# A change to a kernel

A Trainium2 kernel in raw Bass. Each change is traced through the code before it is run; then its result is given, and at the end why.

## The inputs

From the reference program:

~~~python
D_MODEL = 1024
BATCH = 1
SEQ = 512
DEPTH = 2
CHUNK = 64
LN_EPS = 1e-5
GMLP_HEADS = 4
GMLP_WIDTH = D_MODEL
GMLP_HEAD_DIM = GMLP_WIDTH // GMLP_HEADS
GMLP_BLOCK = 128
POOL_WINDOWS = (2, 4, 8, 16)
POOL_GROUPS = len(POOL_WINDOWS)
POOL_WIDTH = D_MODEL
POOL_GROUP_DIM = POOL_WIDTH // POOL_GROUPS
EVEN_IN = 3 * GMLP_WIDTH + 2 * POOL_WIDTH
EVEN_MIX = GMLP_WIDTH + POOL_WIDTH
MLA_HEADS = 16
MLA_NOPE = 128
MLA_ROPE = 64
MLA_V = 128
MLA_Q_RANK = 256
MLA_KV_RANK = 128
MLA_WIDTH = MLA_HEADS * MLA_V
ODD_IN = MLA_Q_RANK + MLA_KV_RANK + MLA_ROPE + MLA_WIDTH
ROPE_THETA = 10000.0
Q_BLOCK = 128
ATTN_SCALE = (MLA_NOPE + MLA_ROPE) ** -0.5
DEEPNORM_ALPHA = (2.0 * DEPTH) ** 0.25
DEEPNORM_BETA = (8.0 * DEPTH) ** -0.25
N_EVEN = (DEPTH + 1) // 2
N_ODD = DEPTH // 2
D_MIX = D_MODEL
D_RET = D_MIX // 2
D_SB = D_MIX - D_RET
RET_HEADS = 4
RET_HEAD_DIM = D_RET // RET_HEADS
SB_HEADS = 8
SB_HEAD_DIM = D_SB // SB_HEADS
ROPE_BASE = 10000.0
EPS = 1e-6
ADA_SCALE = 0.2
def setup_inputs(seed=0):
    out = dict(first_inputs(seed))
    for name, value in second_inputs(seed + 1).items():
        if name != "x":
            out[name + "_2"] = value
    return out
def setup_inputs(seed=0):
    import zlib
    import numpy as np
    out = dict(_drawn_inputs(seed))
    spreads = {}
    factors = {'ada_b': 8.0,
     'gmlp_norm_g': 8.0,
     'gmlp_norm_b': 8.0,
     'gmlp_bs': 8.0,
     'pool_b': 8.0,
     'pool_scale': 4.383,
     'mla_q_norm_g': 8.0,
     'mla_kv_norm_g': 8.0,
     'norm_g_2': 8.0,
     'b_ada_2': 3.576,
     'final_g_2': 2.809}
    for name, (base, spread) in spreads.items():
        noise = np.random.default_rng([zlib.crc32(name.encode()), seed]).standard_normal(out[name].shape)
        drawn = base * np.exp(spread * noise) if base else spread * noise
        out[name] = __import__('jax').numpy.asarray(drawn.astype(out[name].dtype))
    for name, factor in factors.items():
        out[name] = (out[name] * factor).astype(out[name].dtype)
    return out
~~~

## The kernel

This version passes the check below. Parts that the changes do not touch are left out, as marked.

~~~python
from contextlib import ExitStack
import numpy as np
import concourse.bass as bass
from concourse import mybir
F32 = mybir.dt.float32
F32R = mybir.dt.float32r
I32 = mybir.dt.int32
ALU = mybir.AluOpType
ACT = mybir.ActivationFunctionType
AX = mybir.AxisListType
P = 128
D = 1024
S = 512
NB = S // P
DC = D // P
DEPTH = 4
HD = 256
GH = 4
WINDOWS = (2, 4, 8, 16)
PAD = 16
MH = 16
MLA_ROPE = 64
MLA_SCALE = (128 + 64) ** -0.5
ALPHA = (2.0 * 2) ** 0.25
RH = 4
SP_PAIRS = 4
TILE = 2048
HEAD_COLS = 1280
QUARTER = 512
SEC = 8
UNITS = 3 * DEPTH
MASKED = -1.0e30
INV_2PI = float(1.0 / (2.0 * np.pi))
HALF_PI = float(np.pi / 2)
PI_DOWN = 3.1415925
ROUND = 1.5 * 2.0 ** 23
TWO_PI_PARTS = (6.28125, 0.0019350051879882812, 3.0199159795e-07)
COL = {}
# ... lines 39 to 44 left out
NCOL = _n
MAT = {}
# ... lines 47 to 50 left out
NMAT = _m
def plan_steps():
# ... lines 53 to 59 left out
    def begin(cols=TILE):
        T = st["T"]
        st["T"] += 1
        steps.append(dict(op="tile", T=T, cols=cols))
        return T
    def chunk(kind, T, tmp=True, post=True, cast=False, val=False, **kw):
        C = st["C"]
# ... lines 67 to 86 left out
    def stat(width, eps, mean, lhs, count_bank, banks):
        d = dict(stat=st["stat"], width=width, eps=eps, mean=mean, lhs=lhs, count_bank=count_bank, banks=banks)
        st["stat"] += 1
        steps.append(dict(op="stat_cols", **d))
        return d
    def redux(u):
        d = chunk("redux", None, tmp=False, post=True, u=u)
        redux_chunk[u] = d["C"]
    def after_tile(T):
        if T % 8 == 0 and T >= 8 and T // 8 + 1 < UNITS:
            redux(T // 8 + 1)
        if T == first_out1:
            redux(6)
# ... lines 100 to 102 left out
    for h in range(GH):
        T = begin()
# ... lines 105 to 109 left out
    for kind in ("U", "Z", "ZB"):
        for i in range(4):
            T = begin()
# ... lines 113 to 118 left out
    def pool_mm(g):
        for e in range(2):
            chunk("Y", None, g=g, e=e, n=2 * g + e)
    for g in range(4):
        T = begin()
# ... lines 124 to 130 left out
    for n in range(DC):
        T = begin()
# ... lines 133 to 137 left out
    T = begin()
    chunk("QC", T, n=0, sub=0, tmp=False, post=False)
    chunk("QC", T, n=1, sub=1, tmp=False, post=False)
    T = begin()
# ... lines 142 to 145 left out
    for i in range(8):
        T = begin()
# ... lines 148 to 171 left out
    for n in range(DC):
        T = begin()
# ... lines 174 to 178 left out
    for l in (2, 3):
# ... lines 180 to 184 left out
        for u in range(9):
            a = u - 1
            if u < 8:
                T = begin()
            if a >= 0:
                steps.append(dict(op="att_scores", l=l, u=a, g=base + a))
            if u < 8:
# ... lines 192 to 198 left out
                T = begin()
# ... lines 200 to 217 left out
        for i in range(4):
            T = begin()
# ... lines 220 to 226 left out
def build(nc, wt, adat, colst, matst, rmatst, xt, pos, wst, bst, poolt, decayt, rot, out):
    steps, totals, tile_done, tmp_owner, redux_chunk, head_tile = plan_steps()
    NT = totals["T"]
    cols_of = {T: HEAD_COLS if head_tile <= T < head_tile + MH // 2 else TILE for T in range(NT)}
    with ExitStack() as ctx:
        def sem(name):
            return ctx.enter_context(nc.semaphore(name))
        at = [(nc.sbuf_base + 31) // 32 * 32]
        def place(name, shape, dt, offset=None):
            n = 4 * int(np.prod(shape[1:]))
            n = (n + 31) // 32 * 32
            if offset is None:
                offset = at[0]
                at[0] += n
            return nc.alloc_sbuf_tensor_at(name, shape, dt, offset=offset)
# ... lines 242 to 283 left out
        KB = 1024
# ... lines 285 to 305 left out
        kv_tok = place("kv_tok", [P, NB, P], F32, b + 12 * KB)
        kr_hi = place("kr_hi", [P, S], F32R, b + 14 * KB)
        kr_lo = place("kr_lo", [P, S], F32R, b + 16 * KB)
        cos1 = place("cos1", [P, S], F32, b + 18 * KB)
        sin1 = place("sin1", [P, S], F32, b + 20 * KB)
# ... lines 311 to 314 left out
        qr_hi = place("qr_hi", [P, S], F32R, b + 30 * KB)
        qr_lo = place("qr_lo", [P, S], F32R, b + 32 * KB)
# ... lines 317 to 322 left out
        pT = place("pT", [P, NB, S], F32, b + 34 * KB)
# ... lines 324 to 328 left out
        rope_t = place("rope_t", [P, S], F32, s_at)
        rope_y = place("rope_y", [P, S], F32, s_at + 2 * KB)
        qr_f = place("qr_f", [P, S], F32, s_at + 4 * KB)
# ... lines 332 to 351 left out
        bank = ctx.enter_context(nc.psum_tensor("bank", [P, 8, S], F32))
# ... lines 353 to 356 left out
        def col(name, i=0, n=1):
            return cols[:, COL[name] + i:COL[name] + i + n]
        def f(t):
            return t.bitcast(F32)
# ... lines 361 to 414 left out
        rsum_done = sem("rsum_done")
        p_done = sem("p_done")
        t_full = sem("t_full")
        t_taken = sem("t_taken")
        pv_full = sem("pv_full")
        ol_hi_done = sem("ol_hi_done")
        ol_lo_done = sem("ol_lo_done")
        o_full = sem("o_full")
        o_taken = sem("o_taken")
        mc_hi_done = sem("mc_hi_done")
        mc_lo_done = sem("mc_lo_done")
        qn_full = sem("qn_full")
        qn_hi_done = sem("qn_hi_done")
        qn_lo_done = sem("qn_lo_done")
        ql_full = sem("ql_full")
        ql_hi_done = sem("ql_hi_done")
        ql_lo_done = sem("ql_lo_done")
        qr_full = sem("qr_full")
        qr_taken = sem("qr_taken")
        qr_val = sem("qr_val")
        qr_hi_done = sem("qr_hi_done")
        qr_lo_done = sem("qr_lo_done")
        z_full = sem("z_full")
        z_abs = sem("z_abs")
        z_log = sem("z_log")
        sp_val = sem("sp_val")
        sp_hi_done = sem("sp_hi_done")
        sp_lo_done = sem("sp_lo_done")
        cum_full = sem("cum_full")
        a_exp = sem("a_exp")
        a_hi_done = sem("a_hi_done")
        a_lo_done = sem("a_lo_done")
# ... lines 447 to 452 left out
        ro_full = sem("ro_full")
        ro_taken = sem("ro_taken")
        rc_full = sem("rc_full")
        rsq_done = sem("rsq_done")
        m_hi_done = sem("m_hi_done")
        m_lo_done = sem("m_lo_done")
        in_order = {e: sem(f"{e}_in_order") for e in ("act", "dve", "pool")}
        block = ctx.enter_context(nc.Block())
        def tri(J):
            a = [(0, 0), (1, 0), (2, 0), (3, 0)]
            b = [(4, 0), (3, 128), (2, 256), (1, 384)]
            return a[J], b[J]
        RET_PLACE = [(0, 0), (1, 0), (2, 0), (1, 384)]
        def chain(eng, name):
            count = [0]
            def link(ins):
                count[0] += 1
                ins.then_inc(in_order[name], 1)
                eng.wait_ge(in_order[name], count[0])
            return link
        def wait_unit_scores(eng, g):
            if g >= 0:
                l, u = g // 8, g % 8
                if u < SP_PAIRS:
                    eng.wait_ge(z_full, SP_PAIRS * l + u + 1)
                else:
                    eng.wait_ge(rs_full, RH * l + u - SP_PAIRS + 1)
        def wait_unit_out(eng, g):
            if g >= 0:
                l, u = g // 8, g % 8
                if u < SP_PAIRS:
                    eng.wait_ge(ao_full, SP_PAIRS * l + u + 1)
                else:
                    eng.wait_ge(ro_full, RH * l + u - SP_PAIRS + 1)
        def wait_tile_done(eng, T):
            if T < 0:
                return
            kind, n = tile_done[T]
            eng.wait_ge(chunk_full if kind == "chunk" else o_full, n)
        def p_of(t, i):
            return (p_odd if t % 2 else p_even)[i][:]
        def splits_in(t):
            if t % 2 == 0 and t + 2 < MH:
                return head_tile + t // 2 + 1
            return head_tile + MH // 2 if t == MH - 1 else None
        def uv_at(j):
            return D + 2 * P * (j // 2 % 2)
        MIX_ORDER = [4, 5, 6, 7, 0, 1, 2, 3]
        T_BASE = {("ln", 1): 0, ("ln", 2): DC, ("h", 2): 2 * DC, ("h", 3): 3 * DC}
        RET_UNIT = [8 * (r // RH) + SP_PAIRS + r % RH for r in range(2 * RH)]
        HEAD_CHUNK = tile_done[head_tile - 1][1]
        stats = [d for d in steps if d["op"] == "stat_cols"]
        RET_INDEX = {d["stat"]: i for i, d in enumerate(d for d in stats if d["lhs"] == "ret2")}
        RET_STAT = {i: s for s, i in RET_INDEX.items()}
        STAT_SUMS = {d["stat"]: i + 1 for i, d in enumerate(d for d in stats if d["lhs"] in ("sums", "squares"))}
        H_BASE = {0: 0, 1: DC, 2: 2 * DC, 3: 3 * DC}
        kinds = [d for d in steps if d["op"] == "chunk"]
        Y_CHUNK = {d["g"]: d["C"] for d in kinds if d["kind"] == "Y" and d["e"] == 1}
        AG_CHUNK = {d["g"]: d["C"] for d in kinds if d["kind"] == "AG"}
        QC_CHUNK = min(d["C"] for d in kinds if d["kind"] == "QC")
        XB_LAST = max(d["C"] for d in kinds if d["kind"] == "XB")
        POST_VT_BEFORE = {}
        before = None
# ... lines 516 to 561 left out
        def _(pe):
            def mm3(dst, ah, al, bh, bl, start, stop):
                pe.matmul(dst, ah, bl, start=start, stop=False, skip_group_check=True)
                pe.matmul(dst, al, bh, start=False, stop=False, skip_group_check=True)
                return pe.matmul(dst, ah, bh, start=False, stop=stop, skip_group_check=True)
            h_seen = [0]
            def wait_h(l, k):
                if 8 * l + k + 1 > h_seen[0]:
                    h_seen[0] = 8 * l + k + 1
                    pe.wait_ge(h_lo_done, h_seen[0])
            layer = [0]
            def chunk(d):
# ... lines 574 to 602 left out
                elif kind in ("OUT0", "OUT1"):
                    for k in range(2 * DC):
                        w = slice(k * P, (k + 1) * P)
                        if kind == "OUT0":
                            if d["n"] == 0 and k == 0:
# ... lines 608 to 621 left out
                else:
                    order = MIX_ORDER if kind in ("OUT2", "OUT3") else range(DC)
                    for i, k in enumerate(order):
                        if kind in ("OUT2", "OUT3"):
                            if d["n"] == 0:
                                pe.wait_ge(m_lo_done, DC * (d["l"] - 2) + i + 1)
                        else:
                            wait_h(layer[0], k)
                        a = k * HD + d["sub"] * P
                        ins = mm3(dst, w_hi[T % 2][:, a:a + P], w_lo[T % 2][:, a:a + P],
                                  h_hi[:, k, :], h_lo[:, k, :], i == 0, i == DC - 1)
                ins.then_inc(chunk_full, 1)
            def head_qr(t):
                T = head_tile + t // 2
                pe.wait_ge(w_lo_done, T + 1)
                if t == 0:
                    pe.wait_ge(qk_lo, 4)
                else:
                    pe.wait_ge(ql_lo_done, t)
                for k in range(2):
                    w = slice(k * 384 + 2 * P, k * 384 + 3 * P)
                    ins = mm3(bank[:, 7, :], w_hi[T % 2][:, w], w_lo[T % 2][:, w],
                              qc_hi[:, k, :], qc_lo[:, k, :], k == 0, k == 1)
                ins.then_inc(qr_full, 1)
            def head_q(t):
                j, e = t // 2, t % 2
                T = head_tile + j
                if e == 0:
                    pe.wait_ge(qr_taken, j + 1)
                else:
                    pe.wait_ge(ql_lo_done, t)
                for k in range(2):
                    w = slice(k * 384 + e * P, k * 384 + (e + 1) * P)
                    ins = mm3(bank[:, 7, :], w_hi[T % 2][:, w], w_lo[T % 2][:, w],
                              qc_hi[:, k, :], qc_lo[:, k, :], k == 0, k == 1)
                ins.then_inc(qn_full, 1)
            def head_ql(t):
                T, e = head_tile + t // 2, t % 2
                pe.wait_ge(qn_lo_done, t + 1)
                w = slice(768 + e * P, 768 + (e + 1) * P)
                mm3(bank[:, 7, :], w_hi[T % 2][:, w], w_lo[T % 2][:, w], qn_hi[:], qn_lo[:],
                    True, True).then_inc(ql_full, 1)
            def head_scores(t, i):
                e = t % 2
                r = slice(64 * e, 64 * e + 64)
                if i == 0:
                    pe.wait_ge(ql_lo_done, t + 1)
                    pe.wait_ge(qr_lo_done, t // 2 + 1)
                if t >= 1:
                    pe.wait_ge(exp_done, NB * (t - 1) + i + 1)
                n = (i + 1) * P
                q = slice(i * P, (i + 1) * P)
                mm3(bank[:, i, 0:n], ql_hi[:, q], ql_lo[:, q], kv_hi[:, 0:n], kv_lo[:, 0:n], True, False)
                mm3(bank[:, i, 0:n], qr_hi[r, q], qr_lo[r, q], kr_hi[r, 0:n], kr_lo[r, 0:n],
                    False, True).then_inc(sc_full, 1)
            def head_turn(t):
                for i in range(NB):
                    g = NB * t + i
                    pe.wait_ge(p_done, g + 1)
                    if g >= 2:
                        pe.wait_ge(t_taken, g - 1)
                    for kb in range(i + 1):
                        ins = pe.transpose(bank[:, 4 + g % 2, kb * P:(kb + 1) * P],
                                           p_of(t, i)[:, kb * P:(kb + 1) * P], ident)
                    ins.then_inc(t_full, 1)
            def head_pv(t):
                pe.wait_ge(t_taken, NB * (t + 1))
                if t >= 1:
                    pe.wait_ge(o_taken, t)
                for kb in range(NB):
                    ins = pe.matmul(bank[:, 6, kb * P:S], kv_tok[:, kb, :], pT[:, kb, kb * P:S],
                                    start=kb == 0, stop=kb == NB - 1, skip_group_check=True)
                ins.then_inc(pv_full, 1)
            def head_o(t):
                j, e = t // 2, t % 2
                T = head_tile + j
                pe.wait_ge(ol_lo_done, t + 1)
                w = slice(uv_at(j) + e * P, uv_at(j) + (e + 1) * P)
                mm3(bank[:, 6, :], w_hi[T % 2][:, w], w_lo[T % 2][:, w], ol_hi[:], ol_lo[:],
                    True, True).then_inc(o_full, 1)
            for d in steps:
                op = d["op"]
                if op == "tile":
                    pe.wait_ge(w_lo_done, d["T"] + 1)
# ... lines 706 to 711 left out
                elif op == "spatial":
                    h = d["h"]
                    if h == 0:
                        pe.wait_ge(ws_done, 1)
                        pe.matmul(bank[:, 4, :], ones, ws[:].rearrange("p h t -> p (h t)"), start=True,
                                  stop=True).then_inc(rows_full, 1)
                        pe.wait_ge(rb_done, 1)
                    pe.wait_ge(post_done, post_of["V", 0, h, 1])
                    for j in range(2):
                        if h >= 1:
                            pe.wait_ge(sv_taken, 2 * (h - 1) + j + 1)
                        for b in range(NB):
                            ins = pe.matmul(bank[:, 4 + j, b * P:(b + 1) * P], vn[:, h % 2, b, j * P:(j + 1) * P],
                                            ws[:, h, :], start=True, stop=True)
                        ins.then_inc(sv_full, 1)
                elif op == "stat_cols":
# ... lines 728 to 836 left out
                elif op == "att_out":
# ... lines 838 to 849 left out
                    else:
                        r = RH * (l - 2) + u - SP_PAIRS
                        pe.wait_ge(ro_taken, r + 1)
                        if r >= 1:
                            pe.wait_ge(mixf_done, RET_UNIT[r - 1] + 1)
                        pe.matmul(bank[:, 6, :], center, stage[:, 0, :], start=True, stop=True).then_inc(rc_full, 1)
        @block.scalar
        def _(act):
            link = chain(act, "act")
            def split_tile(T):
                n = cols_of[T]
                act.wait_ge(w_landed[T % 2], 16 * (T // 2 + 1))
                j = T - head_tile
                if 2 <= j < MH // 2:
                    act.wait_ge(ql_full, 2 * (j - 1))
                    if j >= 4:
                        act.wait_ge(o_full, 2 * (j - 3))
                else:
                    wait_tile_done(act, T - 2)
                if n == TILE:
                    act.activation(w_hi[T % 2][:, 0:n], w_raw[T % 2][:, 0:n], ACT.Copy).then_inc(w_hi_done, 1)
                else:
                    u = uv_at(T - head_tile)
                    act.activation(w_hi[T % 2][:, u:u + 2 * P], w_raw[T % 2][:, D:D + 2 * P], ACT.Copy)
                    act.activation(w_hi[T % 2][:, 0:D], w_raw[T % 2][:, 0:D], ACT.Copy).then_inc(w_hi_done, 1)
            def chunk(d):
                kind, C, l = d["kind"], d["C"], d.get("l", 0)
# ... lines 877 to 938 left out
            act.wait_ge(const_in, 48)
            act.activation(rmats[:].rearrange("p a b -> p (a b)"), rmats_raw[:], ACT.Copy).then_inc(masks_done, 1)
            act.wait_ge(masks_done, 1)
            split_tile(0)
            v_count = 0
            for d in steps:
                op = d["op"]
                if op == "tile":
                    T = d["T"] + 1
# ... lines 948 to 982 left out
                elif op == "trig":
                    act.wait_ge(ang_done, 1)
                    act.activation(sin1[:], ang[:, 1, :], ACT.Sin, scale=col("inv", 1)).then_inc(trig_done, 1)
                    act.wait_ge(ang_done, 2)
                    act.activation(cos1[:], ang[:, 2, :], ACT.Sin).then_inc(trig_done, 1)
                elif op == "kv_transpose":
                    act.wait_ge(kvt_full, 1)
                    act.activation(kv_tok[:].rearrange("p b r -> p (b r)"), bank[:, 4, :],
                                   ACT.Copy).then_inc(kvt_taken, 1)
                elif op == "head":
                    t = d["h"]
                    here, ahead = 0 <= t < MH, t + 1 < MH
                    def exp(i):
                        g = NB * t + i
                        act.wait_ge(max_done, g + 1)
                        if t >= 1:
                            act.wait_ge(rsum_done, g - 3)
                        if t >= 2:
                            act.wait_ge(t_full, NB * (t - 2) + i + 1)
                        act.activation(p_of(t, i), bank[:, i, 0:(i + 1) * P], ACT.Exp, bias=neg_max[:, i:i + 1],
                                       accum_out=esum[:, i:i + 1]).then_inc(exp_done, 1)
                    if here:
                        exp(0)
                    if ahead and t % 2 == 1 or t == -1:
                        j = (t + 1) // 2
                        act.wait_ge(qr_full, j + 1)
                        if j >= 1:
                            act.wait_ge(qr_val, j)
                        act.activation(qr_f[:], bank[:, 7, :], ACT.Copy).then_inc(qr_taken, 1)
                    if here:
                        exp(1)
                    if ahead:
                        act.wait_ge(qn_full, t + 2)
                        if t >= 0:
                            act.wait_ge(ql_full, t + 1)
                        act.activation(qn_hi[:], bank[:, 7, :], ACT.Copy).then_inc(qn_hi_done, 1)
                    if here:
                        exp(2)
                    if ahead:
                        act.wait_ge(ql_full, t + 2)
                        if t >= 0:
                            act.wait_ge(sc_full, NB * (t + 1))
                        act.activation(ql_hi[:], bank[:, 7, :], ACT.Copy).then_inc(ql_hi_done, 1)
                    if here:
                        exp(3)
                    if ahead and t % 2 == 1 or t == -1:
                        act.wait_ge(qr_val, (t + 1) // 2 + 1)
                        act.activation(qr_hi[:], rope_y[:], ACT.Copy).then_inc(qr_hi_done, 1)
                    if 0 <= t - 1 < MH:
                        for i in range(NB):
                            g = NB * (t - 1) + i
                            act.wait_ge(t_full, g + 1)
                            if i == 0 and t >= 2:
                                act.wait_ge(pv_full, t - 1)
                            act.activation(pT[:, 0:i + 1, i * P:(i + 1) * P],
                                           bank[:, 4 + g % 2, 0:(i + 1) * P].rearrange("p (a b) -> p a b", b=P),
                                           ACT.Copy).then_inc(t_taken, 1)
                        act.wait_ge(pv_full, t)
                        if t >= 2:
                            act.wait_ge(o_full, t - 1)
                        act.activation(ol_hi[:], bank[:, 6, :], ACT.Copy).then_inc(ol_hi_done, 1)
                    if splits_in(t) is not None:
                        split_tile(splits_in(t))
                elif op == "att_scores" and d["u"] < SP_PAIRS:
                    s = SP_PAIRS * (d["l"] - 2) + d["u"]
                    nc.scalar.preload_act_table_set("natural_log_exp_and_others")
                    for i in range(6):
                        if i < 5:
                            if i in (1, 3):
                                act.wait_ge(z_abs, 2 * s + i // 2 + 1)
                            else:
                                act.wait_ge(z_full, s + 1)
                                link(act.activation(sp_f[:, i, :], bank[:, 2 + i, :], ACT.Abs))
                            link(act.activation(sp_f[:, i, :], sp_f[:, i, :], ACT.Exp, scale=-1.0))
                            act.activation(sp_f[:, i, :], sp_f[:, i, :], ACT.Ln,
                                           bias=1.0).then_inc(z_log, 1)
                        if i >= 1:
                            act.wait_ge(sp_val, 5 * s + i)
                            act.activation(sp_hi[:, i - 1, :], sp_f[:, i - 1, :],
                                           ACT.Copy).then_inc(sp_hi_done, 1)
                elif op == "att_scores":
                    r = RH * (d["l"] - 2) + d["u"] - SP_PAIRS
                    for i in range(3):
                        n = (S, S, 2 * P)[i]
                        act.wait_ge(rs_val, 3 * r + i + 1)
                        act.activation(sp_hi[:, i, 0:n], sp_f[:, i, 0:n], ACT.Copy).then_inc(rs_hi_done, 1)
                elif op == "att_mid":
                    u, l = d["u"], d["l"]
# ... lines 1071 to 1076 left out
                    else:
                        r = RH * (l - 2) + u - SP_PAIRS
                        act.wait_ge(ro_full, r + 1)
                        act.activation(stage[:, 0, :], bank[:, 5, :], ACT.Copy).then_inc(ro_taken, 1)
                elif op == "att_out" and d["u"] >= SP_PAIRS:
                    r = RH * (d["l"] - 2) + d["u"] - SP_PAIRS
# ... lines 1083 to 1085 left out
        def _(dve):
            link = chain(dve, "dve")
            def split_tile(T):
                n = cols_of[T]
                dve.wait_ge(w_hi_done, T + 1)
                if n == TILE:
                    dve.tensor_tensor(w_lo[T % 2][:, 0:n], w_raw[T % 2][:, 0:n], f(w_hi[T % 2][:, 0:n]),
                                      ALU.subtract).then_inc(w_lo_done, 1)
                else:
                    u = uv_at(T - head_tile)
                    dve.tensor_tensor(w_lo[T % 2][:, u:u + 2 * P], w_raw[T % 2][:, D:D + 2 * P],
                                      f(w_hi[T % 2][:, u:u + 2 * P]), ALU.subtract)
                    dve.tensor_tensor(w_lo[T % 2][:, 0:D], w_raw[T % 2][:, 0:D], f(w_hi[T % 2][:, 0:D]),
                                      ALU.subtract).then_inc(w_lo_done, 1)
            def ada_piece(q):
                u, k = q // SEC, q % SEC
                if q >= SEC * UNITS:
                    return
                if q < 2 * SEC:
                    dve.wait_ge(ada_first_landed[q], 16)
                    src = ada_first[:, q, :]
                else:
                    i = q - 2 * SEC
                    dve.wait_ge(ada_landed[i % 2], 16 * (i // 2 + 1))
                    src = ada_raw[:, i % 2, :]
                c = cond[:, 8 * (u // 6) + k:8 * (u // 6) + k + 1]
                if k == 0:
                    if u >= 2:
                        dve.wait_ge(chunk_full, redux_chunk[u - 2] + 1)
                    dve.tensor_scalar(acc[:, u % 2, :], src, c, None, ALU.mult).then_inc(ada_done, 1)
                else:
                    dve.wait_ge(ada_done, q)
                    dve.scalar_tensor_tensor(acc[:, u % 2, :], src, c, acc[:, u % 2, :], ALU.mult,
                                             ALU.add).then_inc(ada_done, 1)
            def rope(src, ct, sn, turned, res, half, signal, wait_before):
                for a in range(0, P, 2 * half):
                    x1, x2 = slice(a, a + half), slice(a + half, a + 2 * half)
                    dve.tensor_tensor(turned[x1, :], src[x2, :], sn[x2, :], ALU.mult)
                    ins = dve.tensor_tensor(turned[x2, :], src[x1, :], sn[x1, :], ALU.mult)
                link(ins)
                link(dve.tensor_tensor(res, src, ct, ALU.mult))
                dve.tensor_tensor(res, res, turned, ALU.add).then_inc(signal, 1)
# ... lines 1128 to 1218 left out
            def h_low(l, k):
                dve.wait_ge(h_hi_done, H_BASE[l] + k + 1)
                dve.wait_ge(h_v_done, H_BASE[l] + k + 1)
                dve.tensor_tensor(h_lo[:, k, :], tmp[:, 2 + k % 2, :], f(h_hi[:, k, :]),
                                  ALU.subtract).then_inc(h_lo_done, 1)
            def h_columns(l):
                shift, scale = mod[:, 24 * l:24 * l + 8], mod[:, 24 * l + 8:24 * l + 16]
# ... lines 1226 to 1239 left out
            def statistics(d):
                si, w = d["stat"], 1.0 / d["width"]
                dve.wait_ge(stc_done, si + 1)
                if d["mean"]:
# ... lines 1244 to 1246 left out
                    link(dve.tensor_tensor(st_var[:], st_sq[:], st_var[:], ALU.subtract))
                    dve.tensor_scalar(st_var[:], st_var[:], 0.0, None, ALU.max).then_inc(stv_done, 1)
                else:
                    dve.tensor_scalar(st_var[:], bank[:, 7, 0:NB], w, None, ALU.mult).then_inc(stv_done, 1)
# ... lines 1251 to 1256 left out
            def angles():
# ... lines 1258 to 1262 left out
                for dst, turn, more in ((a1, 0.0, 0.0), (a2, 0.25, HALF_PI)):
                    link(dve.tensor_scalar(rope_t[:], a0, INV_2PI, turn, ALU.mult, ALU.add))
                    link(dve.tensor_scalar(rope_t[:], rope_t[:], ROUND, None, ALU.add))
                    link(dve.tensor_scalar(rope_t[:], rope_t[:], ROUND, None, ALU.subtract))
                    link(dve.scalar_tensor_tensor(dst, rope_t[:], -TWO_PI_PARTS[0], a0, ALU.mult, ALU.add))
                    link(dve.scalar_tensor_tensor(dst, rope_t[:], -TWO_PI_PARTS[1], dst, ALU.mult, ALU.add))
                    link(dve.scalar_tensor_tensor(dst, rope_t[:], -TWO_PI_PARTS[2], dst, ALU.mult, ALU.add))
                    if more:
                        link(dve.tensor_scalar(dst, dst, more, None, ALU.add))
                    dve.tensor_scalar(dst, dst, PI_DOWN, -PI_DOWN, ALU.min, ALU.max).then_inc(ang_done, 1)
            def head_max(t, i):
                g = NB * t + i
                dve.wait_ge(sc_full, g + 1)
                link(dve.memset(bank[0:64, i, i * P + 64:(i + 1) * P], MASKED))
                if t >= 1:
                    dve.wait_ge(exp_done, g - 3)
                dve.tensor_reduce(neg_max[:, i:i + 1], bank[:, i, 0:(i + 1) * P], AX.X, ALU.max,
                                  negate=True).then_inc(max_done, 1)
            def head(t):
                here, ahead = 0 <= t < MH, t + 1 < MH
                pair = ahead and t % 2 == 1 or t == -1
                j = (t + 1) // 2
                if here:
                    head_max(t, 0)
                    head_max(t, 1)
                if 0 <= t - 2 < MH:
                    dve.wait_ge(o_full, t - 1)
                    dve.wait_ge(chunk_taken, HEAD_CHUNK)
                    dve.tensor_tensor(sz[:, t - 2, :], bank[:, 6, :], sz[:, t - 2, :],
                                      ALU.mult).then_inc(o_taken, 1)
                if ahead:
                    dve.wait_ge(qn_hi_done, t + 2)
                    dve.tensor_tensor(qn_lo[:], bank[:, 7, :], f(qn_hi[:]), ALU.subtract).then_inc(qn_lo_done, 1)
                if pair:
                    dve.wait_ge(qr_taken, j + 1)
                    rope(qr_f[:], cos1[:], sin1[:], rope_t[:], rope_y[:], 32, qr_val, None)
                if here:
                    head_max(t, 2)
                    head_max(t, 3)
                if ahead:
                    dve.wait_ge(ql_hi_done, t + 2)
                    dve.tensor_tensor(ql_lo[:], bank[:, 7, :], f(ql_hi[:]), ALU.subtract).then_inc(ql_lo_done, 1)
                if pair:
                    dve.wait_ge(qr_hi_done, j + 1)
                    dve.tensor_tensor(qr_lo[:], rope_y[:], f(qr_hi[:]), ALU.subtract).then_inc(qr_lo_done, 1)
                if here:
                    for i in range(NB):
                        g = NB * t + i
                        dve.wait_ge(exp_done, g + 1)
                        if t >= 1:
                            dve.wait_ge(p_done, g - 3)
                        dve.reciprocal(rsum[:, i:i + 1], esum[:, i:i + 1]).then_inc(rsum_done, 1)
                    for i in range(NB):
                        dve.wait_ge(rsum_done, NB * t + i + 1)
                        dve.tensor_scalar(p_of(t, i), p_of(t, i), rsum[:, i:i + 1], None,
                                          ALU.mult).then_inc(p_done, 1)
                if 0 <= t - 2 < MH:
                    dve.wait_ge(mc_hi_done, t - 1)
                    dve.tensor_tensor(mixc_lo[:, t - 2, :], sz[:, t - 2, :], f(mixc_hi[:, t - 2, :]),
                                      ALU.subtract).then_inc(mc_lo_done, 1)
                if 0 <= t - 1 < MH:
                    dve.wait_ge(ol_hi_done, t)
                    dve.tensor_tensor(ol_lo[:], bank[:, 6, :], f(ol_hi[:]), ALU.subtract).then_inc(ol_lo_done, 1)
                T = splits_in(t)
                if T is not None:
                    split_tile(T)
                    ada_piece(T - 1 + 2 * SEC)
            dve.wait_ge(cond_done, 1)
            for q in range(2 * SEC):
                ada_piece(q)
            for d in steps:
                op = d["op"]
                if op == "tile":
                    T = d["T"]
                    if T == 0:
                        split_tile(0)
                    if T + 1 < NT:
                        split_tile(T + 1)
                    ada_piece(T + 2 * SEC)
                elif op == "chunk":
# ... lines 1343 to 1368 left out
                elif op == "mixb_split":
                    for n in range(DC):
                        dve.wait_ge(mixb_hi_done, n + 1)
                        dve.tensor_tensor(mixb_lo[:, n, :], park[:, n, :], f(mixb_hi[:, n, :]),
                                          ALU.subtract).then_inc(mixb_lo_done, 1)
                elif op == "h" and d["l"] == 0:
                    h_columns(0)
# ... lines 1376 to 1387 left out
                elif op == "ln":
# ... lines 1389 to 1392 left out
                    for k in range(DC + 1):
                        if k < DC:
                            link(dve.tensor_tensor(x[:, k, :], x[:, k, :], bank[:, 6, :], ALU.mult))
                            dve.tensor_tensor(x[:, k, :], x[:, k, :], bank[:, 5, :], ALU.subtract).then_inc(h_t, 1)
                        if k >= 1 and l == 1:
                            h_low(1, k - 1)
# ... lines 1399 to 1410 left out
                elif op == "q_norm":
# ... lines 1412 to 1415 left out
                    for c in range(2):
                        dve.wait_ge(qk_hi, c + 1)
                        dve.tensor_tensor(qc_lo[:, c, :], qkv[:, c, :], f(qc_hi[:, c, :]),
                                          ALU.subtract).then_inc(qk_lo, 1)
                elif op == "kv_norm":
                    dve.wait_ge(stb_done, d["s"] + 1)
# ... lines 1422 to 1424 left out
                    dve.wait_ge(qk_hi, 3)
                    dve.tensor_tensor(kv_lo[:], kv_f[:], f(kv_hi[:]), ALU.subtract).then_inc(qk_lo, 1)
                elif op == "k_rope":
                    rope(qkv[:, 3, :], cos1[:], sin1[:], rope_t[:], rope_y[:], 32, qk_val, None)
                    dve.wait_ge(qk_hi, 4)
                    dve.tensor_tensor(kr_lo[:], rope_y[:], f(kr_hi[:]), ALU.subtract).then_inc(qk_lo, 1)
                elif op == "head":
                    head(d["h"])
                elif op == "att_scores" and d["u"] < SP_PAIRS:
                    s = SP_PAIRS * (d["l"] - 2) + d["u"]
                    dve.wait_ge(z_full, s + 1)
                    for i in range(7):
                        if i + 1 in (1, 3):
                            link(dve.tensor_scalar(sp_f[:, i + 1, :], bank[:, 3 + i, :], -1.0, None, ALU.mult))
                            dve.tensor_tensor(sp_f[:, i + 1, :], bank[:, 3 + i, :], sp_f[:, i + 1, :],
                                              ALU.max).then_inc(z_abs, 1)
                        if 1 <= i < 6:
                            dve.wait_ge(z_log, 5 * s + i)
                            dve.scalar_tensor_tensor(sp_f[:, i - 1, :], bank[:, 1 + i, :], 0.0,
                                                     sp_f[:, i - 1, :], ALU.max, ALU.add).then_inc(sp_val, 1)
                        if 2 <= i < 7:
                            dve.wait_ge(sp_hi_done, 5 * s + i - 1)
                            dve.tensor_tensor(sp_lo[:, i - 2, :], sp_f[:, i - 2, :],
                                              f(sp_hi[:, i - 2, :]), ALU.subtract).then_inc(sp_lo_done, 1)
                elif op == "att_scores":
                    r = RH * (d["l"] - 2) + d["u"] - SP_PAIRS
# ... lines 1451 to 1461 left out
                    for i in range(3):
                        n = (S, S, 2 * P)[i]
                        dve.wait_ge(rs_hi_done, 3 * r + i + 1)
                        dve.tensor_tensor(sp_lo[:, i, 0:n], sp_f[:, i, 0:n], f(sp_hi[:, i, 0:n]),
                                          ALU.subtract).then_inc(rs_lo_done, 1)
                elif op == "att_mid" and d["u"] < SP_PAIRS:
                    s = SP_PAIRS * (d["l"] - 2) + d["u"]
                    for i in range(5):
                        dve.wait_ge(a_hi_done, 5 * s + i + 1)
                        dve.tensor_tensor(sp_lo[:, i, :], sp_f[:, i, :], f(sp_hi[:, i, :]),
                                          ALU.subtract).then_inc(a_lo_done, 1)
                elif op == "att_out" and d["u"] < SP_PAIRS:
                    s = SP_PAIRS * (d["l"] - 2) + d["u"]
# ... lines 1475 to 1487 left out
                elif op == "mix_split":
                    l = d["l"]
                    for i, k in enumerate(MIX_ORDER):
                        dve.wait_ge(m_hi_done, DC * (l - 2) + i + 1)
                        dve.tensor_tensor(h_lo[:, k, :], mixf[:, k, :], f(h_hi[:, k, :]),
                                          ALU.subtract).then_inc(m_lo_done, 1)
                elif op == "final":
                    dve.wait_ge(stb_done, d["s"] + 1)
# ... lines 1496 to 1499 left out
        def _(pool):
            link = chain(pool, "pool")
            def cast(dst, src):
                return pool.tensor_scalar(dst, src, 1.0, None, ALU.mult)
# ... lines 1504 to 1518 left out
            for d in steps:
# ... lines 1520 to 1545 left out
                elif op == "h" and d["l"] == 0:
                    pool.wait_ge(cols_done, 1)
                    pool.wait_ge(const_in, 48)
                    for k in range(DC):
                        if k >= 2:
                            pool.wait_ge(h_lo_done, k - 1)
                        pool.tensor_scalar(tmp[:, 2 + k % 2, :], x[:, k, :], h_scale[:, 0, k:k + 1],
                                           h_shift[:, 0, k:k + 1], ALU.mult, ALU.add).then_inc(h_v_done, 1)
                elif op == "h" or op == "ln":
                    l = d["l"]
                    if op == "ln" and l == 2:
                        for k in range(DC):
                            pool.wait_ge(x_new, DC + k + 1)
                            sums(k, False, None)
                        continue
                    pool.wait_ge(cols_done, l + 1)
# ... lines 1562 to 1568 left out
                elif op == "q_norm":
                    for c in range(2):
                        pool.wait_ge(qk_val, c + 1)
                        cast(qc_hi[:, c, :], qkv[:, c, :]).then_inc(qk_hi, 1)
                elif op == "kv_norm":
                    pool.wait_ge(qk_val, 3)
                    cast(kv_hi[:], kv_f[:]).then_inc(qk_hi, 1)
                elif op == "k_rope":
                    pool.wait_ge(qk_val, 4)
                    cast(kr_hi[:], rope_y[:]).then_inc(qk_hi, 1)
                elif op == "head":
                    t = d["h"]
                    if 0 <= t - 2 < MH:
                        pool.wait_ge(o_taken, t - 1)
                        cast(mixc_hi[:, t - 2, :], sz[:, t - 2, :]).then_inc(mc_hi_done, 1)
                elif op == "mix_split":
                    l = d["l"]
                    pool.wait_ge(chunk_full, AG_CHUNK[8 * (l - 2) + 7] + 1)
                    for i, k in enumerate(MIX_ORDER):
                        pool.wait_ge(mixf_done, 8 * (l - 2) + i + 1)
                        cast(h_hi[:, k, :], mixf[:, k, :]).then_inc(m_hi_done, 1)
def kernel(x, c, positions, ada_w, ada_b, ln_g, ln_b, e_w_in, gmlp_norm_g, gmlp_norm_b, gmlp_ws, gmlp_bs,
           pool_w, pool_b, pool_scale, e_w_out, o_w_in, mla_q_norm_g, mla_kv_norm_g, mla_w_uq, mla_w_uk,
           mla_w_uv, o_w_out, c_2, norm_g_2, w_ada_2, b_ada_2, w_in_2, w_out_2, final_g_2):
    import concourse.bacc as bacc
    from concourse.bass_utils import run_bass_kernel_spmd as run
    A = np.asarray
    f32 = np.float32
    def rows(w):
        return A(w).reshape(-1, P, w.shape[-1]).transpose(1, 0, 2)
    tiles = []
    def add(t):
        t = t.reshape(P, -1)
        if t.shape[1] < TILE:
            t = np.concatenate([t, np.zeros((P, TILE - t.shape[1]), f32)], axis=1)
        tiles.append(t)
# ... lines 1605 to 1640 left out
    def col(v):
        return A(v).reshape(-1, P).T
    inv1 = (1.0 / (f32(10000.0) ** (np.arange(0, MLA_ROPE, 2, dtype=f32) / f32(MLA_ROPE)))).astype(f32)
    sign = np.tile(np.repeat(np.array([1.0, -1.0], f32), 32), 2)
    colst = np.concatenate([
        col(ada_b), col(b_ada_2), col(c), col(c_2), col(ln_g), col(ln_b), col(gmlp_norm_g), col(gmlp_norm_b),
        col(pool_b), col(pool_scale), col(mla_q_norm_g), col(mla_kv_norm_g), col(norm_g_2), col(final_g_2),
        np.tile(inv1, 4)[:, None], sign[:, None], np.full((P, 1), 1e-5, f32), np.full((P, 1), 1e-6, f32),
# ... lines 1649 to 1681 left out
    args = [nc.dram_tensor(k, v.shape, mybir.dt.from_np(v.dtype), kind="ExternalInput").ap()
            for k, v in arrays.items()]
    out = nc.dram_tensor("out", (P, DC, S), F32, kind="ExternalOutput").ap()
# ... lines 1685 to 1688 left out
~~~

## The check

Each version is built for the chip and then run in the instruction-level simulator with its race detector on. The run must end, and the outputs must be finite and agree with the reference within bounds. A version can fail by a data race, a semaphore race, a deadlock, NaN or inf, wrong values, a read of memory that it has not written, or a refusal by the build. The simulator fills memory that was never written with NaN and refuses most reads of bytes that still belong to an earlier tile.

## Change 1, to the kernel above

~~~diff
--- before.py
+++ after.py
@@ -431,6 +431,8 @@
         ql_lo_done = sem("ql_lo_done")
         qr_full = sem("qr_full")
         qr_taken = sem("qr_taken")
+        qr_cos = sem("qr_cos")
+        qr_turned = sem("qr_turned")
         qr_val = sem("qr_val")
         qr_hi_done = sem("qr_hi_done")
         qr_lo_done = sem("qr_lo_done")
@@ -462,6 +464,7 @@
             a = [(0, 0), (1, 0), (2, 0), (3, 0)]
             b = [(4, 0), (3, 128), (2, 256), (1, 384)]
             return a[J], b[J]
+        TURN_PLACE = [(4, 0), (4, P), (5, 0), (7, 0)]
         RET_PLACE = [(0, 0), (1, 0), (2, 0), (1, 384)]
         def chain(eng, name):
             count = [0]
@@ -637,7 +640,7 @@
                 if t == 0:
                     pe.wait_ge(qk_lo, 4)
                 else:
-                    pe.wait_ge(ql_lo_done, t)
+                    pe.wait_ge(t_taken, NB * (t - 1))
                 for k in range(2):
                     w = slice(k * 384 + 2 * P, k * 384 + 3 * P)
                     ins = mm3(bank[:, 7, :], w_hi[T % 2][:, w], w_lo[T % 2][:, w],
@@ -648,6 +651,8 @@
                 T = head_tile + j
                 if e == 0:
                     pe.wait_ge(qr_taken, j + 1)
+                elif t >= 2:
+                    pe.wait_ge(t_taken, NB * (t - 1))
                 else:
                     pe.wait_ge(ql_lo_done, t)
                 for k in range(2):
@@ -676,21 +681,28 @@
                     False, True).then_inc(sc_full, 1)
             def head_turn(t):
                 for i in range(NB):
-                    g = NB * t + i
-                    pe.wait_ge(p_done, g + 1)
-                    if g >= 2:
-                        pe.wait_ge(t_taken, g - 1)
+                    pe.wait_ge(p_done, NB * t + i + 1)
+                    if i == 0 and t >= 1:
+                        pe.wait_ge(t_taken, NB * t)
+                    if i == NB - 1:
+                        pe.wait_ge(ql_lo_done, min(t + 3, MH))
+                    bk, c0 = TURN_PLACE[i]
                     for kb in range(i + 1):
-                        ins = pe.transpose(bank[:, 4 + g % 2, kb * P:(kb + 1) * P],
+                        ins = pe.transpose(bank[:, bk, c0 + kb * P:c0 + (kb + 1) * P],
                                            p_of(t, i)[:, kb * P:(kb + 1) * P], ident)
                     ins.then_inc(t_full, 1)
             def head_pv(t):
-                pe.wait_ge(t_taken, NB * (t + 1))
                 if t >= 1:
                     pe.wait_ge(o_taken, t)
+                last = (NB - 1) * P
+                pe.wait_ge(t_taken, NB * t + NB - 1)
+                for kb in range(NB - 1):
+                    pe.matmul(bank[:, 6, kb * P:last], kv_tok[:, kb, :], pT[:, kb, kb * P:last],
+                              start=kb == 0, stop=False, skip_group_check=True)
+                pe.wait_ge(t_taken, NB * (t + 1))
                 for kb in range(NB):
-                    ins = pe.matmul(bank[:, 6, kb * P:S], kv_tok[:, kb, :], pT[:, kb, kb * P:S],
-                                    start=kb == 0, stop=kb == NB - 1, skip_group_check=True)
+                    ins = pe.matmul(bank[:, 6, last:S], kv_tok[:, kb, :], pT[:, kb, last:S],
+                                    start=False, stop=kb == NB - 1, skip_group_check=True)
                 ins.then_inc(pv_full, 1)
             def head_o(t):
                 j, e = t // 2, t % 2
@@ -1016,6 +1028,8 @@
                         if t >= 0:
                             act.wait_ge(ql_full, t + 1)
                         act.activation(qn_hi[:], bank[:, 7, :], ACT.Copy).then_inc(qn_hi_done, 1)
+                    if t < MH - 1 and splits_in(t) is not None:
+                        split_tile(splits_in(t))
                     if here:
                         exp(2)
                     if ahead:
@@ -1025,23 +1039,25 @@
                         act.activation(ql_hi[:], bank[:, 7, :], ACT.Copy).then_inc(ql_hi_done, 1)
                     if here:
                         exp(3)
+                    if 0 <= t - 1 < MH:
+                        for i in range(NB):
+                            g = NB * (t - 1) + i
+                            bk, c0 = TURN_PLACE[i]
+                            act.wait_ge(t_full, max(g + 1, NB * (t - 1) + 2))
+                            if i == 0 and t >= 2:
+                                act.wait_ge(pv_full, t - 1)
+                            act.activation(pT[:, 0:i + 1, i * P:(i + 1) * P],
+                                           bank[:, bk, c0:c0 + (i + 1) * P].rearrange("p (a b) -> p a b", b=P),
+                                           ACT.Copy).then_inc(t_taken, 1)
                     if ahead and t % 2 == 1 or t == -1:
                         act.wait_ge(qr_val, (t + 1) // 2 + 1)
                         act.activation(qr_hi[:], rope_y[:], ACT.Copy).then_inc(qr_hi_done, 1)
                     if 0 <= t - 1 < MH:
-                        for i in range(NB):
-                            g = NB * (t - 1) + i
-                            act.wait_ge(t_full, g + 1)
-                            if i == 0 and t >= 2:
-                                act.wait_ge(pv_full, t - 1)
-                            act.activation(pT[:, 0:i + 1, i * P:(i + 1) * P],
-                                           bank[:, 4 + g % 2, 0:(i + 1) * P].rearrange("p (a b) -> p a b", b=P),
-                                           ACT.Copy).then_inc(t_taken, 1)
                         act.wait_ge(pv_full, t)
                         if t >= 2:
                             act.wait_ge(o_full, t - 1)
                         act.activation(ol_hi[:], bank[:, 6, :], ACT.Copy).then_inc(ol_hi_done, 1)
-                    if splits_in(t) is not None:
+                    if t == MH - 1:
                         split_tile(splits_in(t))
                 elif op == "att_scores" and d["u"] < SP_PAIRS:
                     s = SP_PAIRS * (d["l"] - 2) + d["u"]
@@ -1295,16 +1311,16 @@
                     dve.tensor_tensor(qn_lo[:], bank[:, 7, :], f(qn_hi[:]), ALU.subtract).then_inc(qn_lo_done, 1)
                 if pair:
                     dve.wait_ge(qr_taken, j + 1)
-                    rope(qr_f[:], cos1[:], sin1[:], rope_t[:], rope_y[:], 32, qr_val, None)
+                    dve.tensor_tensor(rope_y[:], qr_f[:], cos1[:], ALU.mult).then_inc(qr_cos, 1)
+                T = splits_in(t)
+                if T is not None and t < MH - 1:
+                    split_tile(T)
                 if here:
                     head_max(t, 2)
                     head_max(t, 3)
                 if ahead:
                     dve.wait_ge(ql_hi_done, t + 2)
                     dve.tensor_tensor(ql_lo[:], bank[:, 7, :], f(ql_hi[:]), ALU.subtract).then_inc(ql_lo_done, 1)
-                if pair:
-                    dve.wait_ge(qr_hi_done, j + 1)
-                    dve.tensor_tensor(qr_lo[:], rope_y[:], f(qr_hi[:]), ALU.subtract).then_inc(qr_lo_done, 1)
                 if here:
                     for i in range(NB):
                         g = NB * t + i
@@ -1316,6 +1332,13 @@
                         dve.wait_ge(rsum_done, NB * t + i + 1)
                         dve.tensor_scalar(p_of(t, i), p_of(t, i), rsum[:, i:i + 1], None,
                                           ALU.mult).then_inc(p_done, 1)
+                if pair:
+                    dve.wait_ge(qr_cos, j + 1)
+                    dve.wait_ge(qr_turned, 4 * (j + 1))
+                    dve.tensor_tensor(rope_y[:], rope_y[:], rope_t[:], ALU.add).then_inc(qr_val, 1)
+                if pair:
+                    dve.wait_ge(qr_hi_done, j + 1)
+                    dve.tensor_tensor(qr_lo[:], rope_y[:], f(qr_hi[:]), ALU.subtract).then_inc(qr_lo_done, 1)
                 if 0 <= t - 2 < MH:
                     dve.wait_ge(mc_hi_done, t - 1)
                     dve.tensor_tensor(mixc_lo[:, t - 2, :], sz[:, t - 2, :], f(mixc_hi[:, t - 2, :]),
@@ -1323,9 +1346,9 @@
                 if 0 <= t - 1 < MH:
                     dve.wait_ge(ol_hi_done, t)
                     dve.tensor_tensor(ol_lo[:], bank[:, 6, :], f(ol_hi[:]), ALU.subtract).then_inc(ol_lo_done, 1)
-                T = splits_in(t)
                 if T is not None:
-                    split_tile(T)
+                    if t == MH - 1:
+                        split_tile(T)
                     ada_piece(T - 1 + 2 * SEC)
             dve.wait_ge(cond_done, 1)
             for q in range(2 * SEC):
@@ -1578,6 +1601,13 @@
                     cast(kr_hi[:], rope_y[:]).then_inc(qk_hi, 1)
                 elif op == "head":
                     t = d["h"]
+                    if t % 2 == 1 and t + 1 < MH or t == -1:
+                        j = (t + 1) // 2
+                        pool.wait_ge(qr_taken, j + 1)
+                        for i in range(4):
+                            to, of = slice(32 * i, 32 * i + 32), slice(32 * (i ^ 1), 32 * (i ^ 1) + 32)
+                            pool.tensor_tensor(rope_t[to, :], qr_f[of, :], sin1[of, :], ALU.mult).then_inc(qr_turned, 1)
+                            pool.wait_ge(qr_turned, 4 * j + i + 1)
                     if 0 <= t - 2 < MH:
                         pool.wait_ge(o_taken, t - 1)
                         cast(mixc_hi[:, t - 2, :], sz[:, t - 2, :]).then_inc(mc_hi_done, 1)
~~~

### Trace

1. The hunks in order.
 - Semaphores `qr_cos` and `qr_turned` are added.
 - `TURN_PLACE = [(4, 0), (4, P), (5, 0), (7, 0)]` gives PSUM places for the four transposed rows of a head.
 - `head_qr`: for t > 0 the wait on `ql_lo_done` t becomes `t_taken` NB*(t-1).
 - `head_q`: odd t >= 2 gets the same new wait; t = 1 keeps `ql_lo_done`.
 - `head_turn`: new banks 4, 5 and 7; a wait on `t_taken` NB*t at i = 0; a wait on `ql_lo_done` min(t+3, MH) at i = 3.
 - `head_pv`: bank 6 in two column parts, with two `t_taken` waits.
 - Scalar: the weight split moves ahead of `exp(2)`, and the turn copies move ahead of the `qr_hi` copy.
 - Vector: the rope is cut into a cosine product, a later add and a later `qr_lo`; the split moves earlier.
 - GpSimd: four quadrant products into `rope_t`, counting `qr_turned`.

2. New rope on GpSimd. `pool.tensor_tensor(rope_t[to, :], qr_f[of, :], sin1[of, :], ALU.mult)`: all operands are SBUF, and both inputs start at the same partition. i = 0..3 gives to = 0, 32, 64, 96 and of = 32, 0, 96, 64, the same swap as `rope` with half = 32. The output lies on other partitions than the inputs; the Trainium skill does not give a rule refusing that on GpSimd. PSUM is not touched.
 - Is `rope_t` free? For pair j the pool waits for `qr_taken` j+1, and scalar's copy for j >= 1 waits for `qr_val` j, which follows the vector add that reads `rope_t`. For j = 0 the pool passed `qk_val` 4 in `k_rope`, after the last vector read of `rope_t`.
 - Is `qr_f` overwritten early? Its next write waits for `qr_val` j, and that add waited for `qr_turned` 4*j. Closed.

3. `rope_y`. The cosine product writes it, `qr_cos` j+1 is waited for, and the add follows. The earlier `rope_y` was read by scalar's `qr_hi`, and vector waited for `qr_hi_done` j in the previous pair before its own `qr_lo`. For j = 0, `qk_hi` 4 covers GpSimd's cast. Counts: pairs at t = -1, 1, ..., 13 make 8 increments of `qr_val` and 32 of `qr_turned`. Closed.

4. Parameter of `head_qr`. The PE branch that calls it is left out, so its argument is derived. The j-th call must use tile `head_tile + t // 2`, so t is 2j or 2j+1. For j = 0, t must be 0: `head_q(0)` waits for `qr_taken` 1, so no `ql_lo_done` can come first. For j = 1, t = 3 would have waited for `ql_lo_done` 3 in the passing code, and that needs `head_q(2)`, which itself waits for `qr_taken` 2. So the second call is `head_qr(2)`. In general the call is `head_qr(2j)`.

5. Question: can the new wait of `head_qr(2)` be met? `pe.wait_ge(t_taken, NB * (t - 1))` with t = 2 asks for `t_taken` >= 4, meaning all four turns of head 0 have been copied. Scalar at step t = -1 and step 0 makes no turn copies, since `0 <= t - 1` is false. Step 1 runs, in this order:
 - `exp(0)`;
 - `if ahead and t % 2 == 1`: j = 1, `act.wait_ge(qr_full, 2)`;
 - later `exp(1)`, the `qn_hi` copy, `exp(2)`, the `ql_hi` copy and `exp(3)`;
 - only then the turn copies with g = 0..3, each incrementing `t_taken`.
 `qr_full` 2 comes only from `head_qr(2)`. So PE waits for `t_taken` 4, and scalar waits for `qr_full` 2 before it can issue any of those four copies. `t_taken` is 0 at that moment. Neither can advance.

6. Could another engine raise `t_taken`? Its only printed increment is scalar's copy into `pT`. The left-out scalar lines belong to other step kinds, and the whole `head` branch is printed. The left-out PE order cannot help either: scalar's step 1 needs `qr_full` 2 wherever PE places the call.

7. An independent check through `head_turn(0)`. At i = 3, `pe.wait_ge(ql_lo_done, min(t + 3, MH))` asks for 3, so head 2's latent query must be finished. That needs `head_ql(2)`, `head_q(2)`, `qr_taken` 2, then `qr_full` 2 from `head_qr(2)`, which needs `t_taken` 4, which needs `t_full` 4 from that very i = 3 turn. The cycle closes by data, without scalar's order.

8. The odd case. `head_q(3)` waits for `t_taken` 8, which needs head 1's fourth turn, which waits for `ql_lo_done` 4, which is head 3 itself. It is the same cycle one head later; a middle trip, `head_q(7)`, asks for 24, head 5's fourth turn, which waits for `ql_lo_done` 8. Turn t comes after query t+2 in bank 7, so the counts name a turn one head too late.

9. Remaining places, briefly.
 - Bank 4 holds turn 0 at columns 0 to 127 and turn 1 at 128 to 383. `act.wait_ge(t_full, max(g + 1, NB * (t - 1) + 2))` makes the first copy wait for both, so PE does not write bank 4 under scalar's read. Turn i = 0 of the next head waits for `t_taken` NB*t before reusing it.
 - `head_pv`: the first part covers columns up to 383 for kb = 0..2, with `start` clearing bank 6's bits. The second part starts with `start=False` on columns 384 to 511, whose bits are clear, so it overwrites and then adds, as the Trainium skill's PSUM page states.
 - The `pT` region read by the first part is complete at `t_taken` NB*t + 3.
 - The earlier split keeps its own waits: at t = 2, j = 2, scalar asks for `ql_full` 2, already reached; at t = 4, j = 3, for `ql_full` 4. For j >= 4 (t = 6), `o_full` 2 belongs to early heads. It adds no earlier stop.

10. Weighing. The rope move and the two-part product hold up in the printed lines. The new `t_taken` waits before bank 7's next query do not: the first is met at scalar's step 1, before head 0's turns are copied, and it stands on every schedule. No read of wrong data is seen to precede it. The forecast is that the run stops there, with PE at `head_qr(2)` and scalar at `qr_full` 2.

Verdict before the run: it deadlocks (chance of passing: 3 in 100).

### Result

The version deadlocked.

~~~text
DeadlockException: Deadlock detected!
simulate(): machine quiescent with 45 timeline(s) still parked — deadlock:
  core 0 I-10889: parked on SemWait { wait: SyncWait { sync_type: semaphore, id: 168, ant_name: Some("sc_full"), wait_mode: sem_ge_imm, wait_value: Some(6), wait_reg: None }, receive_overhead_ns: 7 }
  core 0 I-13140: parked on SemWait { wait: SyncWait { sync_type: semaphore, id: 189, ant_name: Some("qr_taken"), wait_mode: sem_ge_imm, wait_value: Some(2), wait_reg: None }, receive_overhead_ns: 35 }
  core 0 I-2949: parked on SemWait { wait: SyncWait { sync_type: semaphore, id: 174, ant_name: Some("t_taken"), wait_mode: sem_ge_imm, wait_value: Some(4), wait_reg: None }, receive_overhead_ns: 29 }
[cut]
~~~

## Trying a fix

Steps 5 and 8 found it: I-2949's `t_taken` 4 fits `head_qr(2)`; I-13140's `qr_taken` 2 and I-10889's `sc_full` 6 follow; the list is cut. Bank 7's previous turn belongs to head t-3, so both counts need `NB * (t - 2)`; `head_qr(2)`, having none, needs `ql_lo_done`.

~~~diff
--- before.py
+++ after.py
@@ -641,5 +641,7 @@
                     pe.wait_ge(qk_lo, 4)
                 else:
-                    pe.wait_ge(t_taken, NB * (t - 1))
+                    pe.wait_ge(ql_lo_done, t)
+                    if t >= 4:
+                        pe.wait_ge(t_taken, NB * (t - 2))
                 for k in range(2):
                     w = slice(k * 384 + 2 * P, k * 384 + 3 * P)
@@ -653,5 +655,5 @@
                     pe.wait_ge(qr_taken, j + 1)
                 elif t >= 2:
-                    pe.wait_ge(t_taken, NB * (t - 1))
+                    pe.wait_ge(t_taken, NB * (t - 2))
                 else:
                     pe.wait_ge(ql_lo_done, t)
~~~

`head_qr(2)` now needs only head 1's `ql_lo`. `head_q(3)` asks for `t_taken` 4, which scalar reaches in step 1, and `head_qr(4)` for 8, reached in step 2. Each count still covers the last copy out of bank 7 before its next write. The left-out PE order likely runs `head_turn(t - 1)` after `head_ql(t + 1)`. The main risk is a later fault in the moved rope or the split product, which the deadlock hid. Chance of passing: 85 in 100.

The patched version passed the check.

The pass confirms that the two corrected counts cure the deadlock; the patched version was not run on a chip. "needs `ql_lo_done`" is too strong: the wait on `sc_full` 6 shows that `head_scores(1, 0)`, which waits for `ql_lo_done` 2, already stood ahead of `head_qr(2)` on PE. That added line was not tested alone. Of the change, only the removal of `pe.wait_ge(ql_lo_done, t)` from `head_qr` is taken back; from t = 4 on the new count already implies it, since the i = 3 turn of head t - 3 waits for `ql_lo_done` t. The order of `head_turn` was guessed at left-out lines.

## Why change 1 failed

The rule comes from the code: a wait needs an increment that does not itself depend on that wait. Turn t - 3 is what query t follows in bank 7. The kernel before the change was protected by `pe.wait_ge(ql_lo_done, t)`, when no turn used that bank.

A chip would hang too: the Trainium skill's page on debugging hangs names an unsatisfiable set of semaphore waits as a cause. That is not run.

The trace in hindsight. The forecast was right. Step 5 decided it, and step 7's independent cycle and step 8's numbers recount correctly. Step 4 derived the argument of `head_qr` because the PE dispatch lines are left out, and step 6 took the left-out scalar lines to belong to other step kinds; the result agrees with both. The pass of the patched version settles, in the simulator only, the doubts of steps 2, 3 and 9 on the rope, banks 4 and 6 and the earlier split, since that code is unchanged there. Step 8's second cycle is gone with the new count in `head_q`.

To carry over. When a wait is added or its count is changed, as here for a PSUM bank that gains a second user, name the last increment it demands and check whether that producer, or an earlier wait on its engine, already depends on the waiting instruction.
